# A change to a kernel

A Trainium2 kernel in raw Bass. Each change is traced through the code before it is run; then its result is given, and at the end why.

## The inputs

From the reference program:

~~~python
D_MODEL = 1024
BATCH = 1
SEQ = 1024
DEPTH = 1
DEC_BATCH = 8
DEC_SEQ = 4
PAST_LEN = 1024
PAGE_SIZE = 128
MLA_HEADS = 8
MLA_NOPE = 64
MLA_ROPE = 32
MLA_V = 64
MLA_Q_LORA = 256
MLA_KV_LORA = 128
MLA_SCALE = (MLA_NOPE + MLA_ROPE) ** -0.5
Q_BLOCK = 128
RET_HEADS = 4
RET_DK = 128
RET_DV = 128
RET_CHUNK = 128
N_EXPERTS = 64
N_GROUPS = 8
TOPK_GROUPS = 4
TOP_K = 6
EXPERT_FF = 256
SHARED_FF = 256
ROUTED_SCALE = 2.5
MOE_BLOCK = 128
ROPE_BASE = 10000.0
LN_EPS = 1e-5
RMS_EPS = 1e-6
DEEPNORM_ALPHA = (2 * DEPTH) ** 0.25
DEEPNORM_BETA = (8 * DEPTH) ** -0.25
IN_SPLITS = (MLA_Q_LORA, MLA_KV_LORA, MLA_ROPE, RET_HEADS * RET_DK, RET_HEADS * RET_DK,
             RET_HEADS * RET_DV, RET_HEADS * RET_DV, D_MODEL, D_MODEL)
IN_WIDTH = sum(IN_SPLITS)
kernel_name = 'hybrid_mla_retention_moe_deepnorm_step'
~~~

The reference program's inputs, by name, type and shape:

~~~text
x_prompt: float32 [1, 1024, 1024]
x_sample: float32 [8, 4, 1024]
cache_ckv: float32 [80, 128, 128]
cache_krope: float32 [80, 128, 32]
state_ret: float32 [8, 4, 128, 128]
page_table: int32 [8, 8]
w_in: float32 [1024, 4512]
q_norm_g: float32 [256]
w_q_up: float32 [256, 768]
kv_norm_g: float32 [128]
w_uk: float32 [128, 512]
w_uv: float32 [128, 512]
ret_gn_g: float32 [512]
w_mla_o: float32 [512, 1024]
w_ret_o: float32 [512, 1024]
w_out: float32 [1024, 1024]
ln1_g: float32 [1024]
ln1_b: float32 [1024]
w_router: float32 [1024, 64]
router_bias: float32 [64]
w_exp_gate: float32 [64, 1024, 256]
w_exp_up: float32 [64, 1024, 256]
w_exp_down: float32 [64, 256, 1024]
w_sh_gate: float32 [1024, 256]
w_sh_up: float32 [1024, 256]
w_sh_down: float32 [256, 1024]
ln2_g: float32 [1024]
ln2_b: float32 [1024]
~~~

## The kernel

This version passes the check below. Parts that the changes do not touch are left out, as marked.

~~~python
from contextlib import ExitStack
import concourse.bass as bass
from concourse import mybir
ALU = mybir.AluOpType
ACT = mybir.ActivationFunctionType
F32 = mybir.dt.float32
F32R = mybir.dt.float32r
I32 = mybir.dt.int32
BF16 = mybir.dt.bfloat16
U32 = mybir.dt.uint32
AX = mybir.AxisListType
P = 128
D = 1024
KD = D // P
NT = 9
TOK = NT * P
# ... lines 17 to 20 left out
XT = 1056
# ... lines 22 to 24 left out
S = 1024
# ... lines 26 to 28 left out
NE, TOPK, FF = 64, 6, 256
# ... lines 30 to 36 left out
SCALE = (NOPE + ROPE) ** -0.5
QCH = ((0, 512), (512, 512), (1024, 128))
LAST_ORDER = range(NT)
NS = DB * DQ
# ... lines 41 to 45 left out
def project(nc, passed, banks, x_hi, x_lo, gw_sb, gw_in, gates, rot, rot_in, a_rot, ident, id_in, a_ident, xT, w_in, w_gate, proj):
    with ExitStack() as ctx:
        sb = lambda n, s, d=F32: ctx.enter_context(nc.sbuf_tensor(n, s, d))
        sem = lambda n: ctx.enter_context(nc.semaphore(n))
# ... lines 50 to 69 left out
        x_in = [sem(f"x_in{i}") for i in range(4)]
# ... lines 71 to 84 left out
        def _(sp):
# ... lines 86 to 97 left out
            with sp.Fori(0, NCHUNK // 2 - 1) as r:
                for c in range(2):
                    split, by_dve, by_act = sp.snap(r * 4 + (2 * c + 2)), sp.snap(r * 8 + (4 + 4 * c)), sp.snap(r * 8 + (4 + 4 * c))
# ... lines 101 to 270 left out
def attention(nc, passed, banks, cq_at, mixT, oT, pages, early, ident, ckv, krp, nxt, a, proj, retT, gateT):
    with ExitStack() as ctx:
        sb = lambda n, s, d=F32: ctx.enter_context(nc.sbuf_tensor("t_" + n, s, d))
        sem = lambda n: nc.alloc_semaphore("t_" + n)
# ... lines 275 to 337 left out
        after = lambda m: first[m] + n_groups(m)
# ... lines 339 to 345 left out
        def blocks(m, g):
# ... lines 347 to 443 left out
        def _(dve):
# ... lines 445 to 484 left out
            def softmax_max(m):
# ... lines 486 to 501 left out
                own = s[:, :, i * P:(i + 1) * P]
# ... lines 503 to 619 left out
        def _(pe):
# ... lines 621 to 714 left out
            def values(m):
# ... lines 716 to 723 left out
                last = 4 * c + 3
# ... lines 725 to 776 left out
def retention(nc, passed, banks, x_hi, x_lo, gw_sb, gw_in, first, rot, rot_in, ident, id_in, ckv, krp, a, proj, retT, gateT, out_ret_p, out_ret_s, out_ckv_p, out_ckv_s, out_kr_p, out_kr_s):
    with ExitStack() as ctx:
        sb = lambda n, s, d=F32: ctx.enter_context(nc.sbuf_tensor("r_" + n, s, d))
        sem = lambda n: nc.alloc_semaphore("r_" + n)
# ... lines 781 to 818 left out
        on = sb("on", [P, NT, P])
# ... lines 820 to 839 left out
        def _(sp):
# ... lines 841 to 850 left out
            def raw(i, h):
                x, ready = ((raw_q, rq_in), (raw_k, rk_in), (raw_v, rv_in))[i]
# ... lines 853 to 946 left out
        def _(dve):
            v = nc.vector
            cos, sin = rot[:, 0], rot[:, 1]
            def split(n):
                if n < NCH:
                    dve.wait_ge(gw_rounded, n + 1)
                    v.tensor_tensor(gw_lo[:, n % 2], gw_sb[:, n % 2], gw_hi[:, n % 2].bitcast(F32), ALU.subtract).then_inc(gw_split, 1)
# ... lines 954 to 1146 left out
        def _(pe):
# ... lines 1148 to 1174 left out
            for h in range(HR):
# ... lines 1176 to 1227 left out
                out_s = ps[4][0:NS, P:2 * P]
# ... lines 1229 to 1270 left out
def mixing(nc, passed, mixT, oT, pages, nxt, wo, wo1_in, a, gateT, tok_list):
    with ExitStack() as ctx:
        sb = lambda n, s, d=F32: ctx.enter_context(nc.sbuf_tensor("x_" + n, s, d))
        sem = lambda n: nc.alloc_semaphore("x_" + n)
# ... lines 1275 to 1323 left out
        def _(act):
            s_ = nc.scalar
            def weights(j, q):
                act.wait_ge(w_in_s[j % 2], 16 * (j // 2) + 16)
                act.wait_ge(b_done, 3 * max(j - 1, 0))
                s_.copy(w_hi[:, j % 2, 4 * q:4 * q + 4], w_raw[:, j % 2, 4 * q:4 * q + 4]).then_inc(w_hi_ok, 1)
            weights(0, 1)
            act.wait_ge(r_in, 64)
            for k in range(4):
                s_.copy(rT_hi[:, k], r_raw[:, k]).then_inc(r_hi_ok, 1)
            weights(1, 0)
            for k in range(4):
                s_.copy(oT_hi[:, k], oT[:, k]).then_inc(o_hi_ok, 1)
# ... lines 1337 to 1340 left out
            for k in range(KD):
                s_.copy(wo_hi[:, k], wo_raw[:, k]).then_inc(wo_hi_ok, 1)
# ... lines 1343 to 1446 left out
def trunk(nc, passed, begun, parts, mixT, ident, early, wo_parts, m_parts, wb, gu_in, ready, pages, wo1_in, w_d, d_in, acc_in, a, h_rows, tok_list, meta):
    with ExitStack() as ctx:
        sb = lambda n, s, d=F32: ctx.enter_context(nc.sbuf_tensor("m_" + n, s, d))
        sem = lambda n: nc.alloc_semaphore("m_" + n)
        G = 3
        xg, list_g, list_s, g_idx, x_in_e, lists_ok, g_ok, w_tok, slot_c, entry, listed = ready
# ... lines 1453 to 1503 left out
        T = ctx.enter_context(nc.psum_tensor("m_T", [P, 2, 512], F32))
        RK = ctx.enter_context(nc.psum_tensor("m_RK", [P, 2, 512], F32))
        R, K = RK[:, 0, :], RK[:, 1, :]
        (w_in_s, c_in, x_in, pl, wo1_hi_ok, wo1_lo_ok, m_hi_ok, m_lo_ok, y_done, z_ok, st, var_ok, rstd_ok,
         scaled, h_ok, h_out, turned, hT_ok, r_done, sc_ok, rt, rt_alone, rk_done, tot_done, slot_ok, gu_done, sgg_ok, a1_ok, act_ok,
         bk, meta_out, built, l_done, y_raw, up_done) = [sem(n) for n in (
# ... lines 1510 to 1512 left out
        x_in_s = [sem(f"x_in{s}") for s in range(3)]
        h_out_s = [sem(f"h_out{s}") for s in range(3)]
        strips_ok = sem("strips_ok")
        low_ok = sem("low_ok")
# ... lines 1517 to 1529 left out
        def _(sp):
# ... lines 1531 to 1547 left out
            for t in range(NT):
                sp.wait_ge(h_ok, t + 1)
                sp.dma_start(h_rows[tok(t), :], z[0:n_of(t), t % 3, :]).then_inc(h_out_s[t % 3], 16)
# ... lines 1551 to 1554 left out
            for t in range(2):
                sp.dma_start(early[:, t * D:(t + 1) * D], h_rows[tok(t), :]).then_inc(acc_in[t], 16)
            sp.wait_ge(bk, BK_STEPS)
            sp.dma_start(meta[0:P, :], meta_i[:]).then_inc(meta_out, 16)
            sp.dma_start(meta[P:P + 1, 0:1], nblk_i[0:1, :]).then_inc(meta_out, 16)
            sp.wait_ge(up_done, 3)
            sp.wait_ge(r_done, NT)
            for s in range(4):
                sp.dma_start(w_d[:, s].rearrange("p k n -> p (k n)"), a["w_exp_dn"][s]).then_inc(d_in[s], 16)
            sp.wait_ge(meta_out, 32)
        @block.gpsimd
        def _(pool):
# ... lines 1567 to 1577 left out
            def listing(t):
                for k in range(TOPK):
                    g.indirect_dma_start(tok_list, bass.IndirectOffsetOnAxis(ap=slot_c[:, t, k:k + 1], axis=0), entry[:, t, k, :], None).then_inc(listed, 16)
# ... lines 1581 to 1587 left out
            for s in range(4):
                pool.wait_ge(g_ok, s + 1)
                g.indirect_dma_start(xg[s][:], None, h_rows, bass.IndirectOffsetOnAxis(ap=g_idx[s][:, 0:1], axis=0), bounds_check=XT - 1, oob_is_err=False).then_inc(x_in_e[s], 16)
        @block.scalar
        def _(act):
            s_ = nc.scalar
            def rounded(t):
                n = n_of(t)
                act.wait_ge(y_done, max(t - 1, 0))
                s_.copy(m_hi[:, t % 2, :, 0:n], mixT[:, :, tok(t)]).then_inc(m_hi_ok, 1)
            def evac(t):
                n = n_of(t)
                act.wait_ge(m_lo_ok, min(t + 1, NT - 1))
                for q in range(2):
                    act.wait_ge(turned, 2 * t + q + 1)
                    s_.copy(hT[:, 4 * q:4 * q + 4, tok(t)], T[:, q, :].rearrange("p (k n) -> p k n", k=4)[:, :, 0:n]).then_inc(hT_ok, 1)
# ... lines 1604 to 1613 left out
            def kept(e):
                act.wait_ge(x_turned, 2 * e + 2)
                s_.copy(xT[:, e].rearrange("p k n -> p (k n)"), Y[1][:].rearrange("p q n -> p (q n)")).then_inc(xT_act, 1)
# ... lines 1617 to 1619 left out
            for n in range(KD):
                k = (n + 4) % KD
                s_.copy(wo1_hi[:, k], w_gu[:, k]).then_inc(wo1_hi_ok, 1)
# ... lines 1623 to 1630 left out
            for g in range(4):
                s_.copy(hb[0:NS, 0, 256 * g:256 * (g + 1)], Y[0][32 * g:32 * g + NS, 0, 0:256]).then_inc(strips_ok, 1)
            for s in range(4):
                act.dma_start(wb[s][:].rearrange("p q k n -> p (q k n)"), a["w_exp_gu"][s]).then_inc(gu_in[s], 16)
# ... lines 1635 to 1645 left out
            act.wait_ge(gu_in[2], 16)
            for j in range(4):
                s_.copy(half_hi[:, :, 2 * j:2 * j + 2, :], wb[2][:, :, 2 * j:2 * j + 2, :]).then_inc(w_hi_ok, 1)
# ... lines 1649 to 1651 left out
        def _(dve):
# ... lines 1653 to 1657 left out
            def statistics(t):
# ... lines 1659 to 1669 left out
                v.bn_stats(bst[0:n, t, 6:12], z[0:n, s, 512:D]).then_inc(st, 1)
# ... lines 1671 to 1736 left out
            def place(b):
# ... lines 1738 to 1753 left out
                if b == NT // G - 1:
                    last, ranks_last = slot[:, G - 1, :], r6[:, G - 1, :]
                    v.scalar_tensor_tensor(last.unsqueeze(1), last.unsqueeze(1), valid[:, NT - 1:NT], dump[:, NT - 1, :].unsqueeze(1), ALU.mult, ALU.add).then_inc(rt_alone, 1)
# ... lines 1757 to 1761 left out
            def build(b):
# ... lines 1763 to 1767 left out
                v.tensor_tensor(ranked[:], iota[:].unsqueeze(1).broadcast_to([P, G * TOPK, P]),
                                r6[:].rearrange("p t k -> p (t k)").unsqueeze(2).broadcast_to([P, G * TOPK, P]), ALU.is_equal).then_inc(built, 1)
                for d in range(2):
                    v.tensor_tensor(placed[:, :, d, :], oh[:], place_l[:, d, T0 * TOPK:(T0 + G) * TOPK].unsqueeze(2).broadcast_to([P, G * TOPK, NE]), ALU.mult).then_inc(built, 1)
# ... lines 1772 to 1859 left out
            for j in range(4):
                dve.wait_ge(w_hi_ok, j + 1)
                at_k = slice(2 * j, 2 * j + 2)
                v.tensor_tensor(w_lo[2][:, :, at_k, :], wb[2][:, :, at_k, :], half_hi[:, :, at_k, :].bitcast(F32), ALU.subtract).then_inc(w_lo_ok, 1)
        @block.tensor
        def _(pe):
# ... lines 1866 to 1975 left out
            for j in range(G * TOPK):
# ... lines 1977 to 1980 left out
            def turn_x(e):
                pe.wait_ge(x_in_e[e], 16)
                for q in range(2):
                    for k in range(4):
                        mm = t_.transpose(Y[1][:, q, k * P:(k + 1) * P], xg[e][:, (4 * q + k) * P:(4 * q + k + 1) * P], ident[:])
# ... lines 1986 to 1988 left out
            pe.wait_ge(gu_in[0], 16)
            pe.wait_ge(xT_act, 1)
            pe.wait_ge(a1_ok, 3)
            for k in range(KD):
                if k == 4:
# ... lines 1994 to 2000 stand in the diff
        W = 4
        xg, list_g, list_s, g_idx, x_in, lists_ok, g_ok, w_tok, slot_c, entry, listed = ready
        shared_aT, w_sd = shared
        w_gu = wb
        GX, xT, x_turned, xT_act, xT_dve, gu_done, w_hi_ok, w_lo_ok = begun
        xT_hi, xT_lo, half_hi, y_sb, w_lo = parts
# ... lines 2007 to 2009 left out
        act_s = sb("act_s", [P, 2, FF])
        aT = sb("aT", [P, 2, 2, P])
        w_hi_at = nc.sbuf_base
# ... lines 2013 to 2019 stand in the diff
        g2, b2 = ln2[:, 0, :], ln2[:, 1, :]
        S = [*GX, YS, AS]
        w_small = sb("w_small", [P, 2])
        diag_small = sb("diag_small", [P, 2, NS])
        w_part = sb("w_part", [P, NT, TOPK])
        sums = sb("sums", [P, NT, 2])
        shift = sb("shift", [P, NT])
        var = sb("var", [P, NT])
        rstd = sb("rstd", [P, NT])
        mhalf = sb("mhalf", [P, 1])
# ... lines 2030 to 2042 stand in the diff
            "over_in over_clear s_ok sig_ok a1_ok "
            "act_ok a_turned aT_ok d_done y_act y_dve".split()]
        block = ctx.enter_context(nc.Block())
        def wait_alone(eng, s, value):
            eng.wait_ge(s, value)
            eng.sem_inc(passed, 1)
        def quads(eng):
            return eng.value_load(meta[P:P + 1, 0:1], min_val=1, max_val=OVER // W)
        def number(eng, b, field, top):
            return eng.value_load(meta[bass.ds(b, 1), field:field + 1], min_val=0, max_val=top)
# ... lines 2053 to 2058 left out
        def _(sp):
            def gate_up(e, s):
                one = slice(e, e + 1) if isinstance(e, int) else bass.ds(e, 1)
                sp.dma_start(w_gu[s][:].rearrange("p q k n -> p (q k n)"), a["w_exp_gu"][one].rearrange("a p n -> p (a n)")).then_inc(gu_in[s], 16)
            def down(e, s):
                one = slice(e, e + 1) if isinstance(e, int) else bass.ds(e, 1)
                sp.dma_start(w_d[:, s].rearrange("p k n -> p (k n)"), a["w_exp_dn"][one].rearrange("a p n -> p (a n)")).then_inc(d_in[s], 16)
# ... lines 2066 to 2072 left out
            def overflow_list(b):
                first = number(sp, b, 1, LIST - P)
                sp.dma_start(over[:, bass.ds(b, 1), :].rearrange("p o two -> p (o two)"), tok_list[bass.ds(first, P), :]).then_inc(over_in, 16)
            for s in range(W):
                refill(1, s, W + s)
            sp.wait_ge(listed, 16 * TOPK * NT)
# ... lines 2079 to 2091 left out
                    refill(r, s, number(sp, sp.snap(r * W + (s - NE + W)), 0, NE - 1))
            r = sp.snap(more + (NE // W - 1))
            for s in range(W):
                refill(r, s, NE - W + s)
# ... lines 2096 to 2109 stand in the diff
            def weights_read(s):
# ... lines 2111 to 2166 stand in the diff
                    sp.dma_start(out_p[t * P:(t + 1) * P, :], acc[t][:]).then_inc(o_out, 16)
                else:
                    sp.dma_start(out_s, acc[t][0:NS]).then_inc(o_out, 16)
            sp.wait_ge(o_out, 16 * NT)
        @block.gpsimd
        def _(pool):
# ... lines 2173 to 2176 left out
            def gather(j, s, n_turned):
                wait_alone(pool, g_ok, j)
                wait_alone(pool, x_turned, n_turned)
                g.indirect_dma_start(xg[s][:], None, h_rows, bass.IndirectOffsetOnAxis(ap=g_idx[s][:, 0:1], axis=0), bounds_check=XT - 1, oob_is_err=False).then_inc(x_in[s], 16)
            def put_rows(n, c, s):
                pool.wait_ge(y_act, n)
                wait_alone(pool, y_dve, n)
                g.indirect_dma_start(y_rows, bass.IndirectOffsetOnAxis(ap=s_idx[s][:, 0:1], axis=0), y_sb[:, c, :], None, bounds_check=8 * XT - 1, oob_is_err=False).then_inc(y_out[c], 16)
            def listing(t):
                for k in range(TOPK):
                    g.indirect_dma_start(tok_list, bass.IndirectOffsetOnAxis(ap=slot_c[:, t, k:k + 1], axis=0), entry[:, t, k, :], None).then_inc(listed, 16)
# ... lines 2188 to 2190 left out
                    listing(NT - 2 + s)
                if s >= 2:
                    put_rows(s - 1, s % 2, s - 2)
            with pool.Fori(1, more + (NE // W - 1)) as r:
                for s in range(W):
                    gather(at(pool, r, W, s + 5), s, at(pool, r, 2 * W, 2 * s + 2))
                    put_rows(at(pool, r, W, s - 1), s % 2, (s - 2) % W)
            r = pool.snap(more + (NE // W - 1))
            for s in range(W + 2):
                put_rows(at(pool, r, W, s - 1), s % 2, (s - 2) % W)
            pool.wait_ge(pl, 1)
            for i, t in enumerate(LAST_ORDER):
                n = rows(t)
                pool.wait_ge(var_ok, i + 1)
                g.tensor_tensor(rstd[0:n, t:t + 1], var[0:n, t:t + 1], mhalf[0:n], ALU.pow).then_inc(rstd_ok, 1)
        @block.scalar
        def _(act):
# ... lines 2208 to 2211 left out
            def turned_act(n, c):
                act.wait_ge(a_turned, n)
                s_.copy(aT[:, c].rearrange("p k n -> p (k n)"), A[:, 0:2 * P]).then_inc(aT_ok, 1)
            def turned(n, c):
                act.wait_ge(x_turned, n)
                s_.copy(xT_hi[:, c].rearrange("p k n -> p (k n)"), GX[1][:].rearrange("p q n -> p (q n)")).then_inc(xT_act, 1)
            def rounded(s, n_in, c, part):
                act.wait_ge(gu_in[s], n_in)
                for j in (2 * part, 2 * part + 1):
                    s_.copy(w_hi[c][:, :, 2 * j:2 * j + 2, :], w_gu[s][:, :, 2 * j:2 * j + 2, :]).then_inc(w_hi_ok, 1)
            def kept(n, c, stored):
# ... lines 2223 to 2225 left out
                s_.copy(y_sb[:, c, 0:512], Y[0][:]).then_inc(y_act, 1)
            gate(1, 0)
            for s in range(1, W):
                turned(2 * s + 4, 1 - s % 2)
                for part in range(2):
                    if s >= 2:
                        if part == 0:
                            kept(s - 1, s % 2, None)
                        rounded((s + 1) % W, 16 if s < W - 1 else 32, 1 - s % 2, part)
                    if part == 0:
# ... lines 2236 to 2241 stand in the diff
                    if not (last and s == W - 1):
                        turned(at(act, r, 2 * W, 2 * s + 4), 1 - c)
                    kept(at(act, r, W, s - 1), c, at(act, r, 8 * W, 16 * (s // 2) - 16))
                    if not (last and s == W - 1):
                        rounded((s + 1) % W, n_in, 1 - c, 0)
                    turned_act(at(act, r, W, s), 1 - c)
# ... lines 2248 to 2253 stand in the diff
            r = act.snap(more + NE // W)
# ... lines 2255 to 2263 stand in the diff
                act.wait_ge(shift_ok, i + 1)
                act.wait_ge(sq_ok, i)
                s_.activation(junk[0:n, 2], acc[t][0:n], ACT.Square, bias=shift[0:n, t:t + 1], accum_out=sums[0:n, t, 1:2]).then_inc(sq_ok, 1)
            for i in range(NT):
                squares(i)
        @block.vector
        def _(dve):
            v = nc.vector
            n_added, tile_added = [0], {}
            def take(j, s, n_in):
                dve.wait_ge(x_in[s], n_in)
# ... lines 2275 to 2292 left out
            def kept(n, c):
                dve.wait_ge(d_done, n)
                dve.wait_ge(s_ok, n)
                v.tensor_copy(y_sb[:, c, 512:D], Y[1][:]).then_inc(y_dve, 1)
# ... lines 2297 to 2307 left out
            def four(r, last=False):
                for s in range(W):
                    c = s % 2
                    if not last:
                        take(at(dve, r, W, s + 4), s, at(dve, r, 16, 16))
                    if not (last and s == W - 1):
# ... lines 2314 to 2317 left out
                    if not (last and s == W - 1):
                        residue(at(dve, r, W, s), (s + 1) % W, 1 - c)
                    if last and s == W - 2:
                        small_weights()
                    if last and s == W - 1:
                        for t, k in ((0, 5), (1, 4), (1, 5)):
                            add_row(t, k)
                    gated(at(dve, r, W, s + 1), c)
# ... lines 2326 to 2344 stand in the diff
                    own = slice(NS * (k % 4), NS * (k % 4 + 1))
                    dve.wait_ge(small_w_ok, k + 1)
                    v.tensor_scalar(diag_small[own, k // 4, :], ident[own, own], w_small[own, k // 4:k // 4 + 1], None, ALU.mult).then_inc(small_ok, 1)
            with dve.Fori(1, NE // W - 2) as r:
# ... lines 2349 to 2359 left out
                four(r)
            v.tensor_scalar(w_part[:], w_tok[:], 1.0 / ALPHA, None, ALU.mult).then_inc(part_ok, 1)
            for k in range(TOPK):
                own = slice(NS * (k % 4), NS * (k % 4 + 1))
# ... lines 2364 to 2378 stand in the diff
                dve.wait_ge(pe_done, i + 1)
                if t in tile_added:
                    dve.wait_ge(added, tile_added[t])
                else:
                    dve.wait_ge(acc_in[t], 16)
                v.scalar_tensor_tensor(acc[t][0:n], acc[t][0:n], ALPHA, S[i % 4][0:n].rearrange("p c n -> p (c n)"), ALU.mult, ALU.add, accum_out=sums[0:n, t, 0:1]).then_inc(joined, 1)
            def mean(i):
# ... lines 2386 to 2388 left out
                v.tensor_scalar(shift[0:n, t:t + 1], sums[0:n, t, 0:1], -1.0 / D, None, ALU.mult).then_inc(shift_ok, 1)
            def variance(i):
# ... lines 2391 to 2393 left out
                v.tensor_scalar(var[0:n, t:t + 1], sums[0:n, t, 1:2], 1.0 / D, LN_EPS, ALU.mult, ALU.add).then_inc(var_ok, 1)
            def gain(i):
# ... lines 2396 to 2398 left out
                v.scalar_tensor_tensor(acc[t][0:n], acc[t][0:n], shift[0:n, t:t + 1], g2[0:n], ALU.add, ALU.mult).then_inc(gained, 1)
            def scaled(i):
                t = LAST_ORDER[i]
                n = rows(t)
# ... lines 2403 to 2416 stand in the diff
                mean(i)
                scaled(i - 1)
            join(NT - 1)
            mean(NT - 1)
# ... lines 2421 to 2425 left out
        def _(pe):
            t_ = nc.tensor
            def turn(s, n_in, n_free):
                pe.wait_ge(x_in[s], n_in)
                if n_free is not None:
                    pe.wait_ge(xT_dve, n_free)
                for q in range(2):
                    for k in range(4):
                        mm = t_.transpose(T[q][:, k * P:(k + 1) * P], xg[s][:, (4 * q + k) * P:(4 * q + k + 1) * P], ident[:])
                    mm.then_inc(x_turned, 1)
            def down(n, c, s, n_in, n_free):
                pe.wait_ge(d_in[s], n_in)
# ... lines 2438 to 2462 left out
            pe.wait_ge(gu_in[1], 16)
# ... lines 2464 to 2475 left out
            def four(r, last=False):
                for s in range(W):
# ... lines 2478 to 2480 left out
                    if not (last and s >= 2):
# ... lines 2482 to 2484 left out
            four(pe.snap(more + (NE // W - 1)), last=True)
# ... lines 2486 to 2488 left out
            def shared_down(i):
                t = LAST_ORDER[i]
                n = rows(t)
                if i >= 4:
                    pe.wait_ge(joined, i - 3)
                for c in range(2):
                    for k in range(2):
# ... lines 2496 to 2516 stand in the diff
            shared_down(3)
            pe.wait_ge(y_act, at(pe, r, W, 0))
            pe.wait_ge(y_dve, at(pe, r, W, 0))
# ... lines 2520 to 2529 left out
def program(nc, a, o):
# ... lines 2531 to 2534 left out
    gateT = dram("gateT", (2 * D, XT))
    h_rows = dram("h_rows", (XT, D))
    y_rows = dram("y_rows", (8 * TOK, D))
# ... lines 2538 to 2545 stand in the diff
        banks = front.enter_context(nc.psum_tensor("banks", [P, 8, 512], F32))
        ident = whole.enter_context(nc.sbuf_tensor("ident", [P, P], F32))
        early = whole.enter_context(nc.sbuf_tensor("early", [P, 2 * D], F32))
        ckv = early[:, 0:NT * KVL].rearrange("p (t c) -> p t c", t=NT)
        krp = early[:, NT * KVL:NT * (KVL + NOPE + ROPE)].rearrange("p (t c) -> p t c", t=NT)
        with (nc.sbuf_tensor("x_hi", [P, KD, XT], F32R) as x_hi, nc.sbuf_tensor("x_lo", [P, KD, XT], F32R) as x_lo,
              nc.sbuf_tensor("gw_sb", [P, 2, KD, P], F32) as gw_sb, nc.sbuf_tensor("gw_hi", [P, 2, KD, P], F32R) as gw_hi,
              nc.sbuf_tensor("gw_lo", [P, 2, KD, P], F32R) as gw_lo, nc.sbuf_tensor("rot", [P, 2, NT, 64], F32) as rot):
            gates = (gw_hi, gw_lo, [banks[:, 0, :], banks[:, 1, :]], gw_rounded, gw_split, g_mm)
            project(nc, passed, banks, x_hi, x_lo, gw_sb, gw_in, gates, rot, rot_in, a["rope64"], ident, id_in, a["ident"], a["xT"], a["w_in"], a["w_gate"], proj)
            with nc.cleanup_on_exit():
                cq_at = retention(nc, passed, banks, x_hi, x_lo, gw_sb, gw_in, gates, rot, rot_in, ident, id_in, ckv, krp, a, proj, retT, gateT, o["ret_p"], o["ret_s"],
                          o["ckv_p"], o["ckv_s"], o["kr_p"], o["kr_s"])
        mix_at = nc.sbuf_base
        with nc.sbuf_tensor("mixT", [P, KD, XT], F32) as mixT, ExitStack() as ctx:
            oT = mixT[:, 4:8, :]
            pages_at = nc.sbuf_base
            pages = ctx.enter_context(nc.sbuf_tensor("pages", [P, 9216], F32))
            w_d = mixT[:].rearrange("p k t -> p (k t)")[:, 0:8 * D].rearrange("p (s k n) -> p s k n", s=4, k=2)
# ... lines 2565 to 2569 left out
            wo, wb, m_parts, xg = [], [], [], []
            acc_at = nc.sbuf_base
            def halves(c):
                for part in ("hi", "lo"):
                    at = nc.sbuf_base
                    wo.append(ctx.enter_context(nc.sbuf_tensor(f"wo{c}_{part}", [P, KD, 512], F32R)))
# ... lines 2576 to 2580 left out
            for part in ("hi", "lo"):
                at = nc.sbuf_base
                m_parts.append(ctx.enter_context(nc.sbuf_tensor(f"m_{part}", [P, 2, KD, P], F32R)))
                for q in range(2):
                    xg.append(nc.alloc_sbuf_tensor_at(f"xg{len(xg)}", [P, D], F32, offset=at + 4 * D * q))
            lists_at = nc.sbuf_base - 4 * 4 * D
            parts_at = nc.sbuf_base
            m_parts.append(ctx.enter_context(nc.sbuf_tensor("z_rows", [P, 3, D], F32)))
            strips_at = nc.sbuf_base
            m_parts.append(ctx.enter_context(nc.sbuf_tensor("strips", [P, 3, D], F32)))
            m_parts.append(nc.alloc_sbuf_tensor_at("ranked", [P, 3 * TOPK, P], BF16, offset=strips_at))
            m_parts.append(nc.alloc_sbuf_tensor_at("placed", [P, 3 * TOPK, 2, NE], BF16, offset=lists_at))
            parts = (nc.alloc_sbuf_tensor_at("xT_hi", [P, 2, KD, P], F32R, offset=pages_at),
                     nc.alloc_sbuf_tensor_at("xT_lo", [P, 2, KD, P], F32R, offset=parts_at + 4 * 4 * D),
                     nc.alloc_sbuf_tensor_at("half_hi", [P, 2, KD, FF], F32R, offset=parts_at),
                     pages[:, 2 * D:4 * D].rearrange("p (c n) -> p c n", c=2),
                     [nc.alloc_sbuf_tensor_at(f"w_lo{q}", [P, 2, KD, FF], F32R, offset=acc_at + 16 * D * q) for q in range(4)])
            late = nc.alloc_sbuf_tensor_at("acc", [P, NT, D], F32, offset=mix_at)
# ... lines 2599 to 2607 stand in the diff
            list_g = ctx.enter_context(nc.sbuf_tensor("list_g", [P, NE + OVER + 4], U32))
            list_s = ctx.enter_context(nc.sbuf_tensor("list_s", [P, NE + OVER + 4], U32))
            g_idx = [ctx.enter_context(nc.sbuf_tensor(f"g_idx{s}", [P, 1], U32)) for s in range(4)]
            ready = (xg, list_g, list_s, g_idx, x_in, lists_ok, g_ok, w_tok, slot_c, entry, listed)
            shared = (pages[:, 6144:6144 + 2 * XT].rearrange("p (k n) -> p k n", k=2), pages[:, 4096:4096 + 2 * D].rearrange("p (k n) -> p k n", k=2))
            GX = [ctx.enter_context(nc.psum_tensor(n, [P, 2, 512], F32)) for n in ("e_G", "e_T")]
# ... lines 2614 to 2620 stand in the diff
    x = np.concatenate([i["x_prompt"].reshape(1024, D), i["x_sample"].reshape(32, D), np.zeros((96, D), f)])
    pos = np.concatenate([np.arange(S), np.tile(PAST + np.arange(DQ), DB), np.zeros(96)]).astype(f)
    def angles(half):
        inv = f(10000.0) ** (-np.arange(half, dtype=f) / f(half))
        ang = pos[:, None] * inv[None, :]
        return np.cos(ang).astype(f), np.sin(ang).astype(f)
    def rows(c, s):
        return np.stack([c, s]).reshape(2, NT, P, -1).transpose(2, 0, 1, 3).reshape(P, -1)
# ... lines 2629 to 2632 left out
    wq = np.concatenate([wq[:, :, 0:NOPE].reshape(QL, 4, P), np.stack([straight, swapped], axis=2).reshape(QL, 4, P)], axis=1)
# ... lines 2634 to 2640 left out
    same = np.kron(np.eye(DB), np.ones((DQ, DQ)))
# ... lines 2642 to 2658 left out
    h = {
# ... lines 2660 to 2663 left out
        "rope_q": np.stack([np.tile(np.concatenate(two), (4, 1))[:, 0:XT] for two in ((c16.T, c16.T), (-s16.T, s16.T))]) * f(SCALE),
# ... lines 2665 to 2702 left out
~~~

## The check

Each version is built for the chip and then run in the instruction-level simulator with its race detector on. The run must end, and the outputs must be finite and agree with the reference within bounds. A version can fail by a data race, a semaphore race, a deadlock, NaN or inf, wrong values, a read of memory that it has not written, or a refusal by the build. The simulator fills memory that was never written with NaN and refuses most reads of bytes that still belong to an earlier tile.

## Change 1, to the kernel above

~~~diff
--- before.py
+++ after.py
@@ -1994,7 +1994,7 @@
                     turn_x(1)
                 mm = t_.matmul(Y[0][:, 0, :], xT[:, 0, k, :], wb[0][:, :, k, :], start=k == 0, stop=k == KD - 1)
             mm.then_inc(e_gu_done, 1)
-def experts(nc, passed, begun, parts, acc_in, acc, pair_in, pairs, diag, junk, shared, ident, wb, gu_in, ready, w_d, d_in, ln2, ln2_in, a, h_rows, tok_list, meta, y_rows, out_p, out_s):
+def experts(nc, passed, begun, parts, acc_in, acc, pair_in, pairs, stack_in, stacks, w_stack, small_rows, junk, shared, ident, wb, gu_in, ready, w_d, d_in, ln2, ln2_in, a, h_rows, tok_list, meta, y_rows, out_p, out_s):
     with ExitStack() as ctx:
         sb = lambda n, s, d=F32: ctx.enter_context(nc.sbuf_tensor("e_" + n, s, d))
         sem = lambda n: ctx.enter_context(nc.semaphore("e_" + n))
@@ -2013,7 +2013,7 @@
         w_hi = (half_hi, sb("w_hi", [P, 2, KD, FF], F32R))
         T = [GX[1][:, i, :] for i in range(2)]
         G = [GX[0][:, i, :] for i in range(2)]
-        pairs = pairs + [nc.alloc_sbuf_tensor_at(f"pair{12 + q}", [P, 2, D], F32, offset=w_hi_at + 8 * D * q) for q in range(2)]
+        stacks = stacks + [nc.alloc_sbuf_tensor_at("stack6", [P, 4, D], F32, offset=w_hi_at)]
         AS = ctx.enter_context(nc.psum_tensor("e_A", [P, 2, 512], F32))
         YS = ctx.enter_context(nc.psum_tensor("e_Y", [P, 2, 512], F32))
         A, Y = AS[:, 0, :], [YS[:, i, :] for i in range(2)]
@@ -2030,13 +2030,10 @@
         small_w_ok, small_ok, pl, diag_ok, part_ok, pe_done, added, joined, shift_ok, sq_ok, var_ok, rstd_ok, gained, out_ok, o_out = [
             sem(n) for n in "small_w_ok small_ok pl diag_ok part_ok pe_done added joined shift_ok sq_ok var_ok rstd_ok gained out_ok o_out".split()]
         rows = lambda t: P if t < NT - 1 else NS
-        SMALL = 10
-        place_of = {(0, 2): (0, 1), (1, 2): (1, 1), (2, 2): (8, 1), (3, 2): (2, 1), (4, 2): (3, 1), (5, 2): (9, 1), (6, 2): (4, 1), (7, 2): (5, 1),
-                    (0, 1): (11, 1), (1, 1): (6, 1), (2, 1): (7, 1), (3, 1): (12, 1), (4, 1): (13, 1), (5, 1): (0, 2), (6, 1): (1, 2), (7, 1): (8, 2),
-                    (0, 0): (2, 2), (1, 0): (13, 2), (2, 0): (0, 3), (3, 0): (1, 3), (4, 0): (2, 3), (5, 0): (11, 2), (6, 0): (6, 2), (7, 0): (7, 2)}
-        ON_PE = [(t, 1 if t < 4 else 2, t) for t in range(NT - 1)] + [(NT - 2, 1, NT - 1)]
-        ADD_ORDER = [(t, 2) for t in range(4)] + [(t, 1) for t in range(4, NT - 2)] + [(t, 0) for t in range(NT - 1)]
-        added_at = lambda t, j: 2 * ADD_ORDER.index((t, j)) + 2
+        stack_of = [(5, 1), (3, 1), (6, 1), (0, 1), (4, 1), (1, 1), (2, 1), (5, 2)]
+        ident4 = sb("ident4", [P, NS])
+        w_quarter = sb("w_quarter", [P, NT - 1, 4])
+        quarter_ok, stacked_ok, small_in = [sem(n) for n in "quarter_ok stacked_ok small_in".split()]
         y_out = [sem(f"y_out{c}") for c in range(2)]
         (over_in, over_clear, s_ok, sig_ok, a1_ok,
          act_ok, a_turned, aT_ok, d_done, y_act, y_dve) = [sem(n) for n in
@@ -2096,14 +2093,15 @@
             def h_tile(t):
                 n = P if t < NT - 1 else NS
                 sp.dma_start(acc[t][0:n], h_rows[t * P:t * P + n, :]).then_inc(acc_in[t], 16)
-            def pair(t, j):
-                u = place_of[t, j][0]
-                sp.dma_start(pairs[u][:].rearrange("p k n -> p (k n)"),
-                             y_rows.rearrange("(t k) n -> t (k n)", k=8)[t * P:(t + 1) * P, 2 * j * D:2 * (j + 1) * D]).then_inc(pair_in[u], 16)
-            def small_pair(j):
+            def pair(t):
+                sp.dma_start(pairs[t][:].rearrange("p k n -> p (k n)"),
+                             y_rows.rearrange("(t k) n -> t (k n)", k=8)[t * P:(t + 1) * P, 4 * D:6 * D]).then_inc(pair_in[t], 16)
+            def stack(t, j):
+                b = stack_of[t][0]
                 for k in (2 * j, 2 * j + 1):
-                    sp.dma_start(pairs[SMALL][NS * (k % 4):NS * (k % 4 + 1), k // 4, :],
-                                 y_rows.rearrange("(t k) n -> t k n", k=8)[(NT - 1) * P:(NT - 1) * P + NS, k, :]).then_inc(pair_in[SMALL], 16)
+                    sp.dma_start(stacks[b][NS * k:NS * (k + 1)], y_rows.rearrange("(t k) n -> t k n", k=8)[t * P:(t + 1) * P, k, :].rearrange("(g p) n -> p g n", p=NS)).then_inc(stack_in[b], 16)
+            def small(k):
+                sp.dma_start(small_rows[k // 4][NS * (k % 4):NS * (k % 4 + 1)], y_rows.rearrange("(t k) n -> t k n", k=8)[(NT - 1) * P:(NT - 1) * P + NS, k, :]).then_inc(small_in, 16)
             def rows_written(n):
                 for c in range(2):
                     wait_alone(sp, y_out[c], sp.snap(more * (8 * W) + 8 * n))
@@ -2111,56 +2109,60 @@
                 wait_alone(sp, gu_done, sp.snap(more * W + (NE - W + s + 1)))
             def down_read(s):
                 wait_alone(sp, d_done, sp.snap(more * W + (NE - W + s + 1)))
-            def pair_after(t, j, t_before, j_before):
-                sp.wait_ge(added, added_at(t_before, j_before))
-                pair(t, j)
+            def pair_added(t):
+                sp.wait_ge(added, 2 * t + 2)
             weights_read(0)
             rows_written(NE - W)
-            pair(0, 2)
-            pair(1, 2)
+            pair(0)
+            pair(1)
             wait_alone(sp, x_turned, sp.snap(more * (2 * W) + 2 * (NE - W + 2)))
-            pair(2, 2)
+            pair(2)
             weights_read(1)
-            pair(3, 2)
-            pair(4, 2)
+            pair(4)
+            pair(5)
             down_read(0)
             h_tile(2)
             h_tile(3)
             wait_alone(sp, x_turned, sp.snap(more * (2 * W) + 2 * NE))
-            pair(5, 2)
+            pair(3)
             weights_read(2)
-            pair(6, 2)
-            pair(7, 2)
-            small_pair(2)
+            pair(6)
+            pair(7)
             down_read(1)
             h_tile(4)
             h_tile(5)
             rows_written(NE - W + 2)
-            pair(0, 1)
+            stack(0, 1)
             weights_read(3)
-            for t in range(1, 5):
-                pair(t, 1)
+            stack(1, 1)
+            stack(2, 1)
             down_read(2)
             h_tile(6)
             h_tile(7)
-            pair_after(5, 1, 0, 2)
-            pair_after(6, 1, 1, 2)
+            pair_added(1)
+            stack(3, 1)
+            pair_added(3)
+            stack(4, 1)
+            rows_written(NE)
+            stack(0, 0)
+            stack(1, 0)
             down_read(3)
             sp.dma_start(g2, a["ln2_g"].partition_broadcast(P)).then_inc(ln2_in, 16)
             sp.dma_start(b2, a["ln2_b"].partition_broadcast(P)).then_inc(ln2_in, 16)
-            rows_written(NE)
-            pair_after(0, 0, 3, 2)
-            pair_after(1, 0, 4, 1)
-            pair_after(2, 0, 5, 1)
-            pair_after(3, 0, 6, 1)
+            for t in (2, 3, 4):
+                stack(t, 0)
+            pair_added(5)
+            stack(5, 1)
+            stack(5, 0)
+            pair_added(7)
+            stack(6, 1)
+            stack(6, 0)
+            sp.wait_ge(pe_done, 1)
+            stack(7, 1)
+            stack(7, 0)
             h_tile(NT - 1)
-            small_pair(1)
-            small_pair(0)
-            pair_after(7, 1, 2, 2)
-            pair_after(4, 0, 0, 0)
-            for t in (5, 6, 7):
-                sp.wait_ge(pe_done, 1 if t == 5 else t - 4)
-                pair(t, 0)
+            for k in range(TOPK):
+                small(k)
             for i, t in enumerate(LAST_ORDER):
                 sp.wait_ge(out_ok, i + 1)
                 if t < NT - 1:
@@ -2236,6 +2238,12 @@
                         turned_act(s, 1 - s % 2)
                 gate(s + 1, s % 2)
             more = quads(act)
+            def quarters(blocks):
+                for k in blocks:
+                    own = slice(NS * k, NS * (k + 1))
+                    s_.copy(ident4[own], ident[own, own]).then_inc(quarter_ok, 1)
+                    for q in range(4):
+                        s_.copy(w_quarter[own, :, q], w_tok[NS * q:NS * (q + 1), 0:NT - 1, k]).then_inc(quarter_ok, 1)
             def four(r, last=False):
                 for s in range(W):
                     c, n_in = s % 2, at(act, r, 16, 16 if s < W - 1 else 32)
@@ -2248,6 +2256,8 @@
                     if not (last and s == W - 1):
                         rounded((s + 1) % W, n_in, 1 - c, 1)
                     gate(at(act, r, W, s + 1), c)
+                    if last and s in (1, 2):
+                        quarters((2 * s - 2, 2 * s - 1))
             with act.Fori(1, more + (NE // W - 1)) as r:
                 four(r)
             four(act.snap(more + (NE // W - 1)), last=True)
@@ -2255,9 +2265,6 @@
             kept(at(act, r, W, -1), 0, at(act, r, 8 * W, -16))
             turned_act(at(act, r, W, 0), 1)
             kept(at(act, r, W, 0), 1, at(act, r, 8 * W, -16))
-            for t, j, at_diag in ON_PE:
-                for k in range(2):
-                    s_.activation(diag[at_diag][:, k, :], ident[:], ACT.Copy, scale=w_tok[:, t, 2 * j + k:2 * j + k + 1]).then_inc(diag_ok, 1)
             def squares(i):
                 t = LAST_ORDER[i]
                 n = rows(t)
@@ -2326,19 +2333,22 @@
                     if last and s == 1:
                         add_row(0, 4)
             def add_row(t, k):
-                u, use = place_of[t, k // 2]
-                assert ADD_ORDER[n_added[0] // 2] == (t, k // 2) and n_added[0] % 2 == k % 2
+                assert (t, k) == (n_added[0] // 2, 4 + n_added[0] % 2)
                 if t not in tile_added:
                     dve.wait_ge(acc_in[t], 16)
                 else:
                     dve.wait_ge(added, tile_added[t])
-                dve.wait_ge(pair_in[u], 16 * use)
-                v.scalar_tensor_tensor(acc[t][:], pairs[u][:, k % 2, :], w_part[:, t, k:k + 1], acc[t][:], ALU.mult, ALU.add).then_inc(added, 1)
+                dve.wait_ge(pair_in[t], 16)
+                v.scalar_tensor_tensor(acc[t][:], pairs[t][:, k % 2, :], w_part[:, t, k:k + 1], acc[t][:], ALU.mult, ALU.add).then_inc(added, 1)
                 n_added[0] += 1
                 tile_added[t] = n_added[0]
-            def add(t, j):
-                add_row(t, 2 * j)
-                add_row(t, 2 * j + 1)
+            def add(t):
+                add_row(t, 4)
+                add_row(t, 5)
+            def stacked_weights():
+                dve.wait_ge(quarter_ok, 20)
+                v.tensor_tensor(w_stack[:].rearrange("p t q n -> p (t q) n"), ident4[:].unsqueeze(1).broadcast_to([P, 4 * (NT - 1), NS]),
+                                w_quarter[:].rearrange("p t q -> p (t q)").unsqueeze(2).broadcast_to([P, 4 * (NT - 1), NS]), ALU.mult).then_inc(stacked_ok, 1)
             def small_weights():
                 dve.wait_ge(part_ok, 1)
                 for k in range(TOPK):
@@ -2364,15 +2374,16 @@
                 v.tensor_copy(w_small[own, k // 4:k // 4 + 1], w_tok[0:NS, NT - 1, k:k + 1]).then_inc(small_w_ok, 1)
             four(dve.snap(more + (NE // W - 1)), last=True)
             r = dve.snap(more + NE // W)
-            add_row(2, 4)
+            stacked_weights()
             wait_alone(dve, y_out[0], at(dve, r, 8 * W, -16))
             take_out(at(dve, r, W, -2), 2)
             kept(at(dve, r, W, -1), 0)
-            for t, k in ((2, 5), (3, 4), (3, 5)):
+            for t, k in ((2, 4), (2, 5), (3, 4)):
                 add_row(t, k)
             wait_alone(dve, y_out[1], at(dve, r, 8 * W, -16))
             take_out(at(dve, r, W, -1), 3)
             kept(at(dve, r, W, 0), 1)
+            add_row(3, 5)
             def join(i):
                 t = LAST_ORDER[i]
                 n = rows(t)
@@ -2403,14 +2414,12 @@
                 dve.wait_ge(rstd_ok, i + 1)
                 dve.wait_ge(gained, i + 1)
                 v.scalar_tensor_tensor(acc[t][0:n], acc[t][0:n], rstd[0:n, t:t + 1], b2[0:n], ALU.mult, ALU.add).then_inc(out_ok, 1)
-            for t in range(4, NT - 2):
-                add(t, 1)
-            add(0, 0)
+            for t in range(4, NT - 1):
+                add(t)
             join(0)
             mean(0)
             dve.wait_ge(ln2_in, 32)
             for i in range(1, NT - 1):
-                add(i, 0)
                 variance(i - 1)
                 gain(i - 1)
                 join(i)
@@ -2496,21 +2505,19 @@
                         t_.matmul(S[i % 4][0:n, c, :], shared_aT[:, k, t * P:t * P + n], w_sd[:, k, c * 512:(c + 1) * 512], start=k == 0, stop=False)
             def routed_small():
                 pe.wait_ge(small_ok, TOPK)
-                pe.wait_ge(pair_in[SMALL], 16 * TOPK)
+                pe.wait_ge(small_in, 16 * TOPK)
                 for q, n in enumerate((P, P // 2)):
                     for c in range(2):
-                        mm = t_.matmul(S[(NT - 1) % 4][0:NS, c, :], diag_small[0:n, q, :], pairs[SMALL][0:n, q, c * 512:(c + 1) * 512], start=False, stop=q == 1)
+                        mm = t_.matmul(S[(NT - 1) % 4][0:NS, c, :], diag_small[0:n, q, :], small_rows[q][0:n, c * 512:(c + 1) * 512], start=False, stop=q == 1)
                 mm.then_inc(pe_done, 1)
             def routed(i):
                 t = LAST_ORDER[i]
-                of_tile = [(j, at_diag) for tile, j, at_diag in ON_PE if tile == t]
-                for j, at_diag in of_tile:
-                    u, use = place_of[t, j]
-                    pe.wait_ge(diag_ok, 2 * at_diag + 2)
-                    pe.wait_ge(pair_in[u], 16 * use)
-                    for k in range(2):
-                        for c in range(2):
-                            mm = t_.matmul(S[i % 4][:, c, :], diag[at_diag][:, k, :], pairs[u][:, k, c * 512:(c + 1) * 512], start=False, stop=k == 1 and (j, at_diag) == of_tile[-1])
+                b, use = stack_of[t]
+                pe.wait_ge(stacked_ok, 1)
+                pe.wait_ge(stack_in[b], 64 * use)
+                for c in range(2):
+                    for q in range(4):
+                        mm = t_.matmul(S[i % 4][NS * q:NS * (q + 1), c, :], w_stack[:, t, q, :], stacks[b][:, q, c * 512:(c + 1) * 512], start=False, stop=True)
                 mm.then_inc(pe_done, 1)
             shared_down(0)
             shared_down(1)
@@ -2538,8 +2545,8 @@
     tok_list = dram("tok_list", (LIST, 2))
     meta = dram("meta", (P + 1, 2), I32)
     with nc.semaphore("passed") as passed, ExitStack() as whole:
-        gw_in, gu_in, x_in, pair_in, d_in, w_mix_in = [[whole.enter_context(nc.semaphore(f"{n}{s}")) for s in range(c)] for n, c in
-                                      (("gw_in", 2), ("gu_in", 4), ("x_in_e", 4), ("pair_in", 14), ("d_in", 4), ("w_mix_in", 2))]
+        gw_in, gu_in, x_in, pair_in, stack_in, d_in, w_mix_in = [[whole.enter_context(nc.semaphore(f"{n}{s}")) for s in range(c)] for n, c in
+                                      (("gw_in", 2), ("gu_in", 4), ("x_in_e", 4), ("pair_in", 8), ("stack_in", 7), ("d_in", 4), ("w_mix_in", 2))]
         acc_in = [whole.enter_context(nc.semaphore(f"acc_in{t}")) for t in range(NT)]
         id_in, lists_ok, g_ok, listed, gw_rounded, gw_split, g_mm, rot_in, r_in, sg0_in, wo1_in, ln2_in, x_turned, xT_act, xT_dve, gu_done, w_hi_ok, w_lo_ok = [whole.enter_context(nc.semaphore(n)) for n in "id_in lists_ok g_ok listed gw_rounded gw_split g_mm rot_in r_in sg0_in wo1_in ln2_in x_turned xT_act xT_dve e_gu_done w_hi_ok w_lo_ok".split()]
         front = whole.enter_context(ExitStack())
@@ -2599,9 +2606,10 @@
             acc = [early[:, 0:D], early[:, D:2 * D]] + [late[:, q, :] for q in (0, 1, 2, 3, 4, 5, 8)]
             ln2 = late[:, 6:8, :]
             junk = nc.alloc_sbuf_tensor_at("junk", [P, 3, D], F32, offset=mix_at + 4 * NT * D)
-            pairs = [nc.alloc_sbuf_tensor_at(f"pair{u}", [P, 2, D], F32, offset=acc_at + 8 * D * u) for u in range(12)]
-            diag = [nc.alloc_sbuf_tensor_at(f"diag{t}", [P, 2, P], F32, offset=parts_at + 4 * 4 * D + 8 * P * t) for t in range(NT - 1)]
-            diag.append(nc.alloc_sbuf_tensor_at("diag8", [P, 2, P], F32, offset=pages_at + 4 * D))
+            pairs = [nc.alloc_sbuf_tensor_at(f"pair{t}", [P, 2, D], F32, offset=acc_at + 8 * D * u) for t, u in enumerate((0, 1, 8, 9, 2, 3, 4, 5))]
+            stacks = [nc.alloc_sbuf_tensor_at(f"stack{b}", [P, 4, D], F32, offset=acc_at + 16 * D * b) for b in range(6)]
+            w_stack = nc.alloc_sbuf_tensor_at("w_stack", [P, NT - 1, 4, NS], F32, offset=parts_at + 16 * D)
+            small_rows = [nc.alloc_sbuf_tensor_at("small_rows0", [P, D], F32, offset=parts_at + 20 * D), nc.alloc_sbuf_tensor_at("small_rows1", [P, D], F32, offset=pages_at + 4 * D)]
             w_tok = ctx.enter_context(nc.sbuf_tensor("w_tok", [P, NT, TOPK], F32))
             slot_c = ctx.enter_context(nc.sbuf_tensor("slot_c", [P, NT, TOPK], U32))
             entry = ctx.enter_context(nc.sbuf_tensor("entry", [P, NT, TOPK, 2], F32))
@@ -2614,7 +2622,7 @@
             begun = (GX, pages[:, 0:2 * D].rearrange("p (c k n) -> p c k n", c=2, k=KD), x_turned, xT_act, xT_dve, gu_done, w_hi_ok, w_lo_ok)
             with nc.cleanup_on_exit():
                 trunk(nc, passed, begun, parts, mixT, ident, early, wo, m_parts, wb, gu_in, ready, pages, wo1_in, w_d, d_in, acc_in, a, h_rows, tok_list, meta)
-            experts(nc, passed, begun, parts, acc_in, acc, pair_in, pairs, diag, junk, shared, ident, wb, gu_in, ready, w_d, d_in, ln2, ln2_in, a, h_rows, tok_list, meta, y_rows, o["y_p"], o["y_s"])
+            experts(nc, passed, begun, parts, acc_in, acc, pair_in, pairs, stack_in, stacks, w_stack, small_rows, junk, shared, ident, wb, gu_in, ready, w_d, d_in, ln2, ln2_in, a, h_rows, tok_list, meta, y_rows, o["y_p"], o["y_s"])
 def host_arrays(i):
     import numpy as np
     f = np.float32
~~~

### Trace

1. The diff, in order.
   - `experts` takes `stack_in, stacks, w_stack, small_rows` in place of `diag`.
   - `stack6` [P,4,D] replaces pair12/13 at `w_hi_at`.
   - `place_of`, `ON_PE` and `ADD_ORDER` go; `stack_of`, `ident4`, `w_quarter` and the semaphores `quarter_ok stacked_ok small_in` come.
   - SP: `pair(t)` loads k=4,5, `stack(t,j)` loads k=2j,2j+1 in quarters, and `small(k)` loads the sample rows; the issue order changes.
   - ACT: `quarters` is added in the last `four`, and the diag activations go.
   - DVE: `add_row` covers only k=4,5; `stacked_weights` is new; the adds are reordered.
   - PE: `routed` does eight matmuls into 32-partition slices of S; `routed_small` reads `small_rows`.
   - `program`: 8 pair and 7 stack semaphores, and new placements.

2. Does the new arithmetic equal the old? `stacks[b][NS * k:NS * (k + 1)]` takes `rearrange("(g p) n -> p g n", p=NS)`, so partition 32k+p, column block g holds row 32g+p of choice k. `w_quarter[own, :, q]` takes `w_tok[NS * q:NS * (q + 1), 0:NT - 1, k]`, so partition 32k+p holds the weight of row 32q+p. `ident4[own]` is a 32x32 identity in each block. Contracting 128 partitions with M=32 gives, at output row n, the sum over k=0..3 of w·y for row 32q+n. It lands at `S[...][NS * q:NS * (q + 1)]`, which is the right place. Choices 4 and 5 go through `w_part` (w/ALPHA) and the join multiplies by ALPHA. All six choices are counted once.

3. Is the PSUM accumulation sound? For tiles 0 to 7 `shared_down` opens each bank with `start=k == 0` over all 128 partitions and 512 columns, so every quadrant's bits are set. The new matmuls use `start=False` and add. `stop=True` on each of four quadrants stops only that output, and the Trainium skill's PSUM page says the last flag has no effect on the bits. The output starts are 0, 32, 64 and 96, which are legal column tiles. The increment sits on the last matmul, and the TensorE page says matmuls complete in program order.

4. Bytes. A pair is 8 KiB and a stack 16 KiB, both from `acc_at`. `w_lo` slots cover units 0-7, unit 8 is xg0/xg1 (m_hi, 8 KiB), unit 9 is xg2/xg3, and units 10-11 are `half_hi` at `parts_at`. The pairs map t0,t1→0,1; t2,t3→8,9; t4..t7→2..5. Stacks cover b0=0,1; b1=2,3; b2=4,5; b3=6,7; b4=8,9; b5=10,11. The lines that place `wb` are left out; the subtraction from `wb[2]` into `w_lo[2]` and the refill order fit the two sharing one place.

5. Is each pair slot free when loaded? `pair(0)`, `pair(1)` follow `weights_read(0)`; `pair(2)` follows x_turned for NE-W+2 experts (xg0 and xg1); `pair(4)`, `pair(5)` follow `weights_read(1)`; `pair(3)` follows x_turned for all NE; `pair(6)`, `pair(7)` follow `weights_read(2)`. Each wait names the last reader of that unit.

6. Is each stack slot free?
   - t0 into b5 (`half_hi`, c=0): its last user is s=2, and `weights_read(2)` precedes.
   - t1 into b3 and t2 into stack6 (`w_hi`, c=1): both follow `weights_read(3)`.
   - t3 into b0: `pair_added(1)` waits added>=4, which covers tiles 0 and 1.
   - t4 into b4: added>=8 covers tiles 2 and 3.
   - t5 into b1: added>=12 covers tiles 4 and 5.
   - t6 into b2: added>=16 covers tiles 6 and 7.
   - t7 into b5 again: `sp.wait_ge(pe_done, 1)`, and pe_done 1 is the end of `routed(0)`, which read b5.

7. Are the y rows written before they are read? The old order read j=2 after NE-W experts, j=1 after NE-W+2 and j=0 after NE. The new one keeps that: pairs after `rows_written(NE - W)`, `stack(.,1)` after `rows_written(NE - W + 2)`, `stack(.,0)` and `small` after `rows_written(NE)`.

8. Semaphore counts. Each `stack` issues two DMAs of 16, so a tile gives 64; `64 * use` is 64, and 128 for t7. Tile 7's increments on stack_in[5] start only after `routed(0)`, so the wait for 64 cannot be met by them. `small_in` reaches 6·16=96. `quarter_ok` reaches 4·(1+4)=20, since s=1 gives blocks 0,1 and s=2 gives blocks 2,3. pair_in is used once per tile.

9. Do the adds keep the assert? The calls give (0,4) at s=1; (0,5),(1,4),(1,5) at s=3; then (2,4),(2,5),(3,4); (3,5); then tiles 4..7. Each equals (n//2, 4+n%2).

10. Could SP and DVE block each other? The adds of tiles 0-3 need pairs 0-3 and h_tile(2), h_tile(3), all issued before `pair_added(1)`. Tiles 4-7 need pairs 4-7 and h_tile(4..7), issued before it too. All 16 adds precede `join(0)`, so `pair_added(7)` needs no join. `join(0)` needs `routed(0)`, whose stack was issued before `pair_added(5)`. The ln2 loads are also earlier. There is no cycle.

11. `w_stack` at parts_at+16D is 8·4·32·4 = 4 KiB, exactly xT_lo c=0. Could PE still read it? `stacked_weights` follows DVE's last `gated`, for expert NE; that data needs expert 63's gate matmuls, and expert 62, the last c=0 user, precedes. The body of `gated` is left out, but its operand cannot exist earlier. PE then waits `stacked_ok`.

12. `small_rows0` is xT_lo c=1 and `small_rows1` is xT_hi c=1 (pages_at+4096 to 8192). `junk` starts at mix_at+36864 = pages_at+3072; slice 2, the one `squares` writes, is 11264 to 15360, clear of both. Uses of slices 0 and 1 are not in the printed lines. `small_rows1` is read on 64 partitions and k=4,5 write exactly 64, so nothing unwritten is read.

13. With the diag activations gone, does `squares` still run after y_sb is free? shift_ok follows join, pe_done, stack_in[5], and `stack(0, 0)` after `rows_written(NE)`. Ordered.

14. Operands: the product in `stacked_weights` has two SBUF inputs starting at partition 0, with the same broadcast form as `ranked`. ACT copies between quadrants resemble the existing `w_small` copy and are 32 partitions wide.

15. Space: `ident4` and `w_quarter` add 256 bytes per partition, and four semaphores are added. The totals cannot be formed from the printed lines.

16. Forecast: no fault is found. The riskiest access is tile 7's reuse of stack 5, closed by `sp.wait_ge(pe_done, 1)`; next is `w_stack` over xT_lo. What remains is the unseen totals of SBUF and semaphores. A pass is expected.

Verdict before the run: it passes the check (chance of passing: 83 in 100).

### Result

The version passed the check. It also gave the right result on a Trainium2 chip.

## Why change 1 passed

A near version failed with a data race:

~~~text
RaceCondition: Serialization hazard (Pool instruction with Q7 core 2 reading SBUF partitions 32-47 then Pool instruction with Q7 core 0 reading SBUF partitions 32-47): the earlier instruction completes at semaphore $200 >= 496 and engine Pool has only waited for $200 >= 480 when the current instruction issues; two Q7 cores both reading, or both writing, the same 16 SBUF partitions at the same time can corrupt data and hang the Pool engine (seen on trn2 hardware). Make the Pool engine wait for the earlier instruction's completion before it issues the current one.
Earlier instruction:
[cut]
~~~

From that version to this one:

~~~diff
--- before.py
+++ after.py
@@ -2198,9 +2198,4 @@
                     gather(at(pool, r, W, s + 5), s, at(pool, r, 2 * W, 2 * s + 2))
                     put_rows(at(pool, r, W, s - 1), s % 2, (s - 2) % W)
-            for k in range(4):
-                own = slice(NS * k, NS * (k + 1))
-                g.tensor_copy(ident4[own], ident[own, own]).then_inc(quarter_ok, 1)
-                for q in range(4):
-                    g.tensor_copy(w_quarter[own, :, q], w_tok[NS * q:NS * (q + 1), 0:NT - 1, k]).then_inc(quarter_ok, 1)
             r = pool.snap(more + (NE // W - 1))
             for s in range(W + 2):
@@ -2244,4 +2239,10 @@
                 gate(s + 1, s % 2)
             more = quads(act)
+            def quarters(blocks):
+                for k in blocks:
+                    own = slice(NS * k, NS * (k + 1))
+                    s_.copy(ident4[own], ident[own, own]).then_inc(quarter_ok, 1)
+                    for q in range(4):
+                        s_.copy(w_quarter[own, :, q], w_tok[NS * q:NS * (q + 1), 0:NT - 1, k]).then_inc(quarter_ok, 1)
             def four(r, last=False):
                 for s in range(W):
@@ -2256,4 +2257,6 @@
                         rounded((s + 1) % W, n_in, 1 - c, 1)
                     gate(at(act, r, W, s + 1), c)
+                    if last and s in (1, 2):
+                        quarters((2 * s - 2, 2 * s - 1))
             with act.Fori(1, more + (NE // W - 1)) as r:
                 four(r)
~~~

The easiest place to break is who builds `ident4` and `w_quarter`. Their copies move 32-partition blocks, for example `w_tok[NS * q:NS * (q + 1), 0:NT - 1, k]`, so their operands start at partitions 0, 32, 64 and 96.

The near version ran them as `g.tensor_copy` on Pool, right after the `pool.Fori` loop of gathers and `put_rows`. In a Pool compute instruction the cores count from the operand's start partition, so an operand starting at 32 puts core 0 on 32-47. The message's earlier instruction has core 2 on those partitions. Its semaphore steps by 16 (480, 496), so it is likely an indirect DMA reading its index column. The later one is likely the copy from `w_tok[32:64]` at k=0, q=1; the printed part of the message names neither. No Pool wait covered 496.

The rule, from the message: two Q7 cores may not both read the same 16 partitions unless Pool has waited for the earlier instruction.

Here `s_.copy(w_quarter[own, :, q], ...)` runs on ScalarE, which has no Q7 cores. The calls sit in the last `four` at s=1 and s=2, and `dve.wait_ge(quarter_ok, 20)` matches 4·(1+4)=20. The Pool compute printed after the loop, the `rstd` power, starts at partition 0.

The trace in hindsight. The forecast was right. Steps 2 and 8 decided that the weights are right and complete: the block layout and the count of 20. Steps 5 and 6 closed slot reuse, including tile 7 behind `sp.wait_ge(pe_done, 1)`.

The real risk got little: step 14 passed the ScalarE copies by likeness to the `w_small` copy, which is a VectorE `v.tensor_copy`, and no step asked why the copies are on ScalarE rather than Pool.

Steps 4, 11 and 12 lean on left-out lines: the placing of `wb`, the body of `gated`, and junk slices 0 and 1. The pass settles these for the simulator, and settles the space and semaphore totals of step 15; the chip run gave right values too.

To carry over. When small copies between 32-partition blocks are added, check their engine: on Pool, an operand starting at partition 32 puts core 0 where a start-0 instruction has core 2, so if both read, or both write, those partitions, Pool first needs a wait or an explicit drain that covers the earlier instruction.
